# Raw weight staging split into four tagged slot groups, with the Winograd partial sums moved to the temporary pool

A Trainium2 kernel in Tile, reviewed for correctness before it was run.

## The reference

~~~python
import jax, jax.numpy as jnp
from jax import lax
import numpy as np
D_MODEL = 2048
BATCH = 1
SEQ = 256
DEPTH = 1
HEAD_DIM = 128
N_ATT_HEADS = D_MODEL // (2 * HEAD_DIM)
N_RET_HEADS = D_MODEL // (2 * HEAD_DIM)
D_ATT = N_ATT_HEADS * HEAD_DIM
D_RET = N_RET_HEADS * HEAD_DIM
D_MIX = D_ATT + D_RET
D_IN_PROJ = 3 * D_ATT + 4 * D_RET
DILATED_PATTERNS = ((128, 1), (512, 4), (2048, 16))
RET_CHUNK = 128
D_FF = -(-(8 * D_MODEL) // (3 * 256)) * 256
EPS = 1e-6
kernel_name = 'hybrid_dilated_attn_retention_block'
def rmsnorm(x, w):
    xf = x.astype(jnp.float32)
    xf = xf * lax.rsqrt(jnp.mean(xf * xf, axis=-1, keepdims=True) + EPS)
    return (xf * w.astype(jnp.float32)).astype(x.dtype)
def alibi_slopes(n_heads):
    return jnp.exp2(-8.0 * jnp.arange(1, n_heads + 1, dtype=jnp.float32) / n_heads)
def dilated_window_partial(q, k, v, slopes, window, dilation):
    B, H, S, Dh = q.shape
    half = window // (2 * dilation)
    blk = half
    L = S // dilation
    nb = -(-L // blk)
    Lp = nb * blk
    def to_sub(t):
        return t.reshape(B, H, L, dilation, Dh).transpose(0, 1, 3, 2, 4)
    qb = jnp.pad(to_sub(q), ((0, 0), (0, 0), (0, 0), (0, Lp - L), (0, 0)))
    qb = qb.reshape(B, H, dilation, nb, blk, Dh)
    def key_windows(t):
        tp = jnp.pad(to_sub(t), ((0, 0), (0, 0), (0, 0), (blk, Lp - L + blk), (0, 0)))
        tb = tp.reshape(B, H, dilation, nb + 2, blk, Dh)
        return jnp.concatenate([tb[:, :, :, :-2], tb[:, :, :, 1:-1], tb[:, :, :, 2:]], axis=4)
    kw = key_windows(k)
    vw = key_windows(v)
    s = jnp.einsum('bhrnqd,bhrnkd->bhrnqk', qb, kw) * (Dh ** -0.5)
    lq = jnp.arange(nb)[:, None] * blk + jnp.arange(blk)[None, :]
    lk = jnp.arange(nb)[:, None] * blk - blk + jnp.arange(3 * blk)[None, :]
    dist = jnp.abs(lq[:, :, None] - lk[:, None, :])
    valid = (dist <= half) & (lk[:, None, :] >= 0) & (lk[:, None, :] < L)
    bias = -slopes[:, None, None, None, None] * (dilation * dist).astype(jnp.float32)
    s = jnp.where(valid, s + bias, -jnp.inf)
    m = jnp.max(s, axis=-1)
    p = jnp.exp(s - m[..., None])
    den = jnp.sum(p, axis=-1)
    num = jnp.einsum('bhrnqk,bhrnkd->bhrnqd', p, vw)
    num = num.reshape(B, H, dilation, Lp, Dh)[:, :, :, :L].transpose(0, 1, 3, 2, 4).reshape(B, H, S, Dh)
    m = m.reshape(B, H, dilation, Lp)[..., :L].transpose(0, 1, 3, 2).reshape(B, H, S)
    den = den.reshape(B, H, dilation, Lp)[..., :L].transpose(0, 1, 3, 2).reshape(B, H, S)
    return num, m, den
def dilated_mixture_attention(q, k, v, slopes):
    q, k, v = (t.astype(jnp.float32) for t in (q, k, v))
    parts = [dilated_window_partial(q, k, v, slopes, w, d) for (w, d) in DILATED_PATTERNS]
    m_all = jnp.max(jnp.stack([p[1] for p in parts], axis=0), axis=0)
    num = 0.0
    den = 0.0
    for (n_i, m_i, d_i) in parts:
        w_i = jnp.exp(m_i - m_all)
        num = num + w_i[..., None] * n_i
        den = den + w_i * d_i
    return num / den[..., None]
def retention_direction(q, k, v, log_gamma, strict):
    B, H, S, Dh = q.shape
    C = RET_CHUNK
    nc = S // C
    idx = jnp.arange(C, dtype=jnp.float32)
    rel = idx[:, None] - idx[None, :]
    inside = (rel > 0) if strict else (rel >= 0)
    decay_mask = jnp.where(inside, jnp.exp(log_gamma[:, None, None] * jnp.maximum(rel, 0.0)), 0.0)
    q_dec = jnp.exp(log_gamma[:, None] * (idx + 1.0))[..., None]
    k_dec = jnp.exp(log_gamma[:, None] * (C - 1.0 - idx))[..., None]
    chunk_dec = jnp.exp(log_gamma * C)[:, None, None]
    def to_chunks(t):
        return t.reshape(B, H, nc, C, Dh).transpose(2, 0, 1, 3, 4)
    def step(state, qkv):
        qc, kc, vc = qkv
        inner = jnp.einsum('bhid,bhjd->bhij', qc, kc) * decay_mask
        o = jnp.einsum('bhij,bhjd->bhid', inner, vc) + jnp.einsum('bhid,bhde->bhie', qc * q_dec, state)
        state = state * chunk_dec + jnp.einsum('bhjd,bhje->bhde', kc * k_dec, vc)
        return state, o
    state0 = jnp.zeros((B, H, Dh, Dh), jnp.float32)
    _, o = lax.scan(step, state0, (to_chunks(q), to_chunks(k), to_chunks(v)))
    return o.transpose(1, 2, 0, 3, 4).reshape(B, H, S, Dh)
def bidirectional_retention(q, k, v, decay_fwd, decay_bwd):
    q, k, v = (t.astype(jnp.float32) for t in (q, k, v))
    q = q * (q.shape[-1] ** -0.5)
    lg_f = -jnp.exp(decay_fwd.astype(jnp.float32))
    lg_b = -jnp.exp(decay_bwd.astype(jnp.float32))
    o_f = retention_direction(q, k, v, lg_f, strict=False)
    flip = lambda t: jnp.flip(t, axis=2)
    o_b = flip(retention_direction(flip(q), flip(k), flip(v), lg_b, strict=True))
    return o_f + o_b
def setup_inputs(seed: int = 0) -> dict:
    key = jax.random.key(seed)
    ks = jax.random.split(key, 16)
    f32 = jnp.float32
    nrm = lambda k, shape, scale: jax.random.normal(k, shape, f32) * scale
    gain = lambda k, shape: 1.0 + 0.01 * jax.random.normal(k, shape, f32)
    base = np.log(-np.log(1.0 - 2.0 ** (-5.0 - np.arange(N_RET_HEADS)))).astype(np.float32)
    base = jnp.asarray(base)[None, :]
    return {
        'x': jax.random.normal(ks[0], (BATCH, SEQ, D_MODEL), f32),
        'norm_mix_w': gain(ks[1], (DEPTH, D_MODEL)),
        'w_in': nrm(ks[2], (DEPTH, D_MODEL, D_IN_PROJ), D_MODEL ** -0.5),
        'ret_decay_fwd': base + 0.05 * jax.random.normal(ks[3], (DEPTH, N_RET_HEADS), f32),
        'ret_decay_bwd': base + 0.05 * jax.random.normal(ks[4], (DEPTH, N_RET_HEADS), f32),
        'ret_norm_w': gain(ks[5], (DEPTH, D_RET)),
        'w_out': nrm(ks[6], (DEPTH, D_MIX, D_MODEL), D_MIX ** -0.5),
        'norm_ffn_w': gain(ks[7], (DEPTH, D_MODEL)),
        'w_gate': nrm(ks[8], (DEPTH, D_MODEL, D_FF), D_MODEL ** -0.5),
        'w_up': nrm(ks[9], (DEPTH, D_MODEL, D_FF), D_MODEL ** -0.5),
        'w_down': nrm(ks[10], (DEPTH, D_FF, D_MODEL), D_FF ** -0.5),
        'norm_final_w': gain(ks[11], (D_MODEL,)),
    }
def reference(x, norm_mix_w, w_in, ret_decay_fwd, ret_decay_bwd, ret_norm_w, w_out,
              norm_ffn_w, w_gate, w_up, w_down, norm_final_w):
    B, S, _ = x.shape
    slopes = alibi_slopes(N_ATT_HEADS)
    splits = [D_ATT, 2 * D_ATT, 3 * D_ATT, 3 * D_ATT + D_RET, 3 * D_ATT + 2 * D_RET, 3 * D_ATT + 3 * D_RET]
    def heads(t):
        return t.reshape(B, S, -1, HEAD_DIM).transpose(0, 2, 1, 3)
    def merge(t):
        return t.transpose(0, 2, 1, 3).reshape(B, S, -1)
    h = x
    for layer in range(DEPTH):
        n = rmsnorm(h, norm_mix_w[layer])
        proj = n @ w_in[layer]
        q_a, k_a, v_a, q_r, k_r, v_r, g_r = jnp.split(proj, splits, axis=-1)
        attn = dilated_mixture_attention(heads(q_a), heads(k_a), heads(v_a), slopes)
        ret = bidirectional_retention(heads(q_r), heads(k_r), heads(v_r),
                                      ret_decay_fwd[layer], ret_decay_bwd[layer])
        ret = ret * lax.rsqrt(jnp.mean(ret * ret, axis=-1, keepdims=True) + EPS)
        ret = merge(ret) * ret_norm_w[layer].astype(jnp.float32)
        ret = ret * jax.nn.silu(g_r.astype(jnp.float32))
        mixed = jnp.concatenate([merge(attn), ret], axis=-1).astype(x.dtype)
        h = h + mixed @ w_out[layer]
        n2 = rmsnorm(h, norm_ffn_w[layer])
        h = h + (jax.nn.silu(n2 @ w_gate[layer]) * (n2 @ w_up[layer])) @ w_down[layer]
    return rmsnorm(h, norm_final_w)
_drawn_inputs = setup_inputs
def setup_inputs(seed=0):
    import zlib
    import numpy as np
    out = dict(_drawn_inputs(seed))
    spreads = {}
    factors = {'norm_mix_w': 5.845, 'ret_norm_w': 8.0, 'norm_ffn_w': 8.0, 'norm_final_w': 5.812}
    for name, (base, spread) in spreads.items():
        noise = np.random.default_rng([zlib.crc32(name.encode()), seed]).standard_normal(out[name].shape)
        drawn = base * np.exp(spread * noise) if base else spread * noise
        out[name] = __import__('jax').numpy.asarray(drawn.astype(out[name].dtype))
    for name, factor in factors.items():
        out[name] = (out[name] * factor).astype(out[name].dtype)
    return out
~~~

## The kernel before

This version passed the check below.

~~~python
import math
from contextlib import ExitStack
import concourse.bass as bass
import concourse.tile as tile
from concourse import mybir
from concourse._compat import with_exitstack
from concourse.masks import make_identity
F32 = mybir.dt.float32
F32R = mybir.dt.float32r
AF = mybir.ActivationFunctionType
ALU = mybir.AluOpType
AX = mybir.AxisListType
P = 128
D = 2048
S = 256
DH = 128
NH = 8
FF = 5632
EPS = 1e-6
KT = D // P
CB = 256
PK = 8
PP = 4
NB = 512
SCALE = DH ** -0.5
NEG = -1e30
GROUPS = ((0, 4, 4), (4, 8, 4), (8, 11, 2))
AHEAD = 3
MAIN = "1a 5a H 2a C T 3a C 6a C 7a 1b C 4a 5b C 2b 6b C 7b M C C 3b 4b"
ORDERS = {
    "out0": "1a 5a 2a 3a S 6a 7a S 1b C 4a C 5b C 2b C 6b C 7b C M 3b C 4b C",
    "out1": "1a 5a 2a C T 3a C T C 6a C 7a 1b 4a C 5b 2b C 6b C 7b M C 3b 4b",
    "gu_first": "1a 5a 2a T 3a T 1b 5b 6a 7a C 4a C 2b C 6b C 7b C M C 3b C 4b C",
    "main": MAIN,
    "short": "1a 5a H 2a C T 3a C 6a C 7a C M C 4a C C C",
    "final": "1a 5a 2a C 3a C 6a C 7a M C 4a K K K K Z",
}
def pieces_of(n_k):
    return [(k, min(PP, n_k - k)) for k in range(0, n_k, PP)]
def steps_of(kind):
    out, k = [], 4 * sum(w[0] == "1" for w in ORDERS[kind].split())
    for w in ORDERS[kind].split():
        if w in "CK":
            out.append((w, k))
            k += 1
        elif w[0].isdigit():
            out.append((int(w[0]), "ab".index(w[1])))
        else:
            out.append((w, 0))
    return out
def tiles_of(kind):
    out = []
    for what, n in steps_of(kind):
        if what in ("C", "K"):
            out.append(n)
        else:
            out += [(n, r, c) for r, c in {1: [(0, 0), (0, 1), (1, 1)], 2: [(1, 0)]}.get(what, [])]
    return out
def kinds_gu():
    out = []
    for lo, hi, _ in GROUPS:
        out.append(["gu_first" if fb == 0 else "main" for fb in range(lo, hi)])
    return out
def kinds_dn():
    return [["short", "final"] if s == 2 else ["main", "main"] for _, _, s in GROUPS]
@with_exitstack
def encoder_layer(ctx: ExitStack, tc: tile.TileContext, xT, x, gains, gain_f, decay, tab, w_qk, w_in, w_st, y):
    nc = tc.nc
    const = ctx.enter_context(tc.tile_pool(name="const", bufs=1))
    rawp = ctx.enter_context(tc.tile_pool(name="rawp", bufs=9))
    wsp = ctx.enter_context(tc.tile_pool(name="wsp", bufs=5))
    actp = ctx.enter_context(tc.tile_pool(name="actp", bufs=24))
    resp = ctx.enter_context(tc.tile_pool(name="resp", bufs=4))
    tmp = ctx.enter_context(tc.tile_pool(name="tmp", bufs=7))
    psum = ExitStack()
    acc = psum.enter_context(tc.tile_pool(name="acc", bufs=3, space=bass.MemoryType.PSUM))
    psm = psum.enter_context(tc.tile_pool(name="psm", bufs=2, space=bass.MemoryType.PSUM))
    def atile(name):
        return actp.tile([P, 2, 2, S], F32R, tag="act", name=name)
    def ttile(name):
        return tmp.tile([P, 2, S], F32, tag="tmp", name=name)
    def ps2(name):
        return acc.tile([P, 2, 2 * S], F32, tag="acc", name=name)
    def ps1(name):
        return psm.tile([P, 2 * S], F32, tag="psm", name=name)
    def split(dst, src, eng=None):
        nc.scalar.activation(dst[:, :, 0, :], src, AF.Copy)
        (eng or nc.vector).tensor_tensor(dst[:, :, 1, :], src, dst[:, :, 0, :].bitcast(F32), op=ALU.subtract)
    def bc(r):
        return r.unsqueeze(1).to_broadcast([P, 2, S])
    def wtile(name):
        return wsp.tile([P, 4, 2, CB], F32R, tag="ws", name=name)
    def raw_tile(name):
        return rawp.tile([P, PP, CB], F32, tag="raw", name=name)
    def load_piece(src, n, name):
        raw = raw_tile(f"raw_{name}")
        nc.sync.dma_start(raw[:, :n, :], src)
        ws = wtile(f"ws_{name}")
        nc.scalar.activation(ws[:, :n, 0, :], raw[:, :n, :], AF.Copy)
        nc.vector.tensor_tensor(ws[:, :n, 1, :], raw[:, :n, :], ws[:, :n, 0, :].bitcast(F32), op=ALU.subtract)
        return [(ws, j) for j in range(n)]
    def mm_feature(ps, ws, a, first, last, begun=False):
        t, j = ws
        for f in range(2):
            start = first and not (begun and f == 0)
            nc.tensor.matmul(ps[:, f, :], t[:, j, 0, f * P:(f + 1) * P], a, start=start, stop=False)
            nc.tensor.matmul(ps[:, f, S:], t[:, j, 1, f * P:(f + 1) * P], a[:, 0, :], start=False, stop=last)
    def mm_token(ps, ws, a, first, last):
        t, j = ws
        for f in range(2):
            nc.tensor.matmul(ps[:, f, :], a[:, 0, f * P:(f + 1) * P], t[:, j, :, :], start=first, stop=False)
            nc.tensor.matmul(ps[:, f, CB:], a[:, 1, f * P:(f + 1) * P], t[:, j, 0, :], start=False, stop=last)
    def project(dram, a_tiles, name, by=mm_feature, ps=None, k=0, steps=()):
        ps = ps2(f"ps_{name}") if ps is None else ps
        steps = dict(steps)
        for src, n in dram:
            for ws in load_piece(src, n, f"{name}_{k}"):
                by(ps, ws, a_tiles[k], k == 0, k == len(a_tiles) - 1)
                k += 1
                if k in steps:
                    steps[k]()
        return ps
    def add_parts(out, ps, name, scale=None):
        c = ttile(f"c_{name}")
        nc.scalar.activation(c, ps[:, :, S:], AF.Copy)
        nc.vector.tensor_tensor(out, ps[:, :, :S], c, op=ALU.add)
    nw = const.tile([P, 2 * KT + NH], F32, name="nw")
    nc.scalar.dma_start(nw, gains)
    zero = actp.tile([P, 2 * S], F32R, tag="act", name="zero")
    nc.gpsimd.memset(zero.bitcast(F32), 0.0)
    ident = const.tile([P, P], F32, name="ident")
    make_identity(nc, ident)
    mean_d = const.tile([P, 1], F32, name="mean_d")
    nc.gpsimd.memset(mean_d, 1.0 / D)
    mean_h = const.tile([P, 1], F32, name="mean_h")
    nc.gpsimd.memset(mean_h, 1.0 / DH)
    mhalf = const.tile([P, 4], F32, name="mhalf")
    nc.gpsimd.memset(mhalf, -0.5)
    def sums_of(t, name):
        s = ttile(f"s_{name}")
        a11, a21, a12, a22 = (t[:, f, i * P:(i + 1) * P] for f in range(2) for i in range(2))
        s5, s2, s3, s4 = (s[:, f, i * P:(i + 1) * P] for f in range(2) for i in range(2))
        nc.gpsimd.tensor_tensor(s5, a22, a21, op=ALU.subtract)
        nc.gpsimd.tensor_tensor(s2, a11, s5, op=ALU.add)
        nc.gpsimd.tensor_tensor(s3, a11, a21, op=ALU.subtract)
        nc.gpsimd.tensor_tensor(s4, a12, s2, op=ALU.subtract)
        a = atile(f"sa_{name}")
        split(a, s)
        return a
    def rsqrt_cols(sq, mean, n, name):
        pm = ps1(f"pm_{name}")
        for i in range(n):
            nc.tensor.matmul(pm[:, i:i + 1], sq[:, i * P:(i + 1) * P], mean, start=True, stop=True)
        ms = tmp.tile([P, 4], F32, tag="ms", name=f"ms_{name}", bufs=2)
        nc.vector.tensor_scalar(ms[:, :n], pm[:, :n], EPS, None, op0=ALU.add)
        col = const.tile([P, n], F32, name=f"col_{name}")
        nc.gpsimd.tensor_tensor(col, ms[:, :n], mhalf[:, :n], op=ALU.pow)
        return col
    def on_rows(col, n, name):
        pr = ps1(f"pr_{name}")
        for i in range(n):
            nc.tensor.transpose(pr[:, i * P:(i + 1) * P], col[:, i:i + 1].to_broadcast([P, P]), ident)
        return pr[:, :n * P]
    def norm_cols(sq2, name):
        sq = tmp.tile([P, S], F32, tag="sq1", name=f"sq1_{name}", bufs=1)
        nc.gpsimd.tensor_tensor(sq, sq2[:, 0, :], sq2[:, 1, :], op=ALU.add)
        return rsqrt_cols(sq, mean_d, 2, name)
    def norm_rows(col, name):
        rr = const.tile([P, S], F32, name=f"rr_{name}")
        nc.vector.tensor_copy(rr, on_rows(col, 2, name))
        return rr
    def weigh_split(dst, src, w):
        for f in range(2):
            nc.scalar.activation(dst[:, f, 0, :], src[:, f, :], AF.Copy, scale=w[:, f:f + 1])
            nc.vector.scalar_tensor_tensor(
                dst[:, f, 1, :], src[:, f, :], w[:, f:f + 1], dst[:, f, 0, :].bitcast(F32),
                op0=ALU.mult, op1=ALU.subtract,
            )
    def sum_squares(accum, src, first, name):
        if first:
            nc.gpsimd.tensor_tensor(accum, src, src, op=ALU.mult)
        else:
            q = ttile(f"sq_{name}")
            nc.gpsimd.tensor_tensor(q, src, src, op=ALU.mult)
            nc.gpsimd.tensor_tensor(accum, accum, q, op=ALU.add)
    def block(w, b, n_k):
        return [(w[b][:, k * CB:(k + n) * CB].rearrange("p (k c) -> p k c", c=CB), n) for k, n in pieces_of(n_k)]
    xt, x4, n1 = [], [], []
    sq_x = const.tile([P, 2, S], F32, name="sq_x")
    firsts = [ps2(f"ps_first{i}") for i in range(2)]
    for i in range(8):
        nc.tensor.matmul(firsts[0][:, 0, :], zero[:, :P], zero, start=i == 0, stop=False)
    for c in range(KT // 2):
        if c % 2 == 0:
            x4.append(resp.tile([P, 2, 2, S], F32, tag="res", name=f"x_{c // 2}"))
        t = x4[-1][:, c % 2]
        nc.sync.dma_start(t, xT[c])
        xt.append(t)
        half = raw_tile(f"raw_first{c}")
        src = w_qk[c].rearrange("p (k c) -> p k c", c=CB)
        step = 4 if c else 2
        for k in range(0, 4, step):
            nc.sync.dma_start(half[:, k:k + step], src[:, k:k + step])
        a = atile(f"n1_{c}")
        if c == 0:
            nc.scalar.activation(a[:, 0, 0, :1], zero[:, :1].bitcast(F32), AF.Copy)
        weigh_split(a, t, nw[:, 2 * c:2 * c + 2])
        n1 += [a[:, f] for f in range(2)]
        ws = wtile(f"ws_first{c}")
        for k in range(0, 4, step):
            w, r = ws[:, k:k + step], half[:, k:k + step]
            nc.scalar.activation(w[:, :, 0, :], r, AF.Copy)
            nc.vector.tensor_tensor(w[:, :, 1, :], r, w[:, :, 0, :].bitcast(F32), op=ALU.subtract)
        for i in range(2):
            for f in range(2):
                mm_feature(firsts[i], (ws, 2 * i + f), n1[2 * c + f], c + f == 0, 2 * c + f == KT - 1, i == 0)
        sum_squares(sq_x, t, c == 0, f"x{c}")
    tabs = []
    dec = const.tile([P, 2 * NH], F32, name="dec")
    rates = const.tile([P, 2 * NH], F32, name="rates")
    r1 = []
    def load_tables():
        for i in range(2):
            t = rawp.tile([P, 2, 2, S], F32, tag="raw", name=f"tabs{i}")
            nc.sync.dma_start(t, tab[:, 2 * i:2 * i + 2])
            tabs.extend(t[:, u] for u in range(2))
        nc.sync.dma_start(dec, decay.partition_broadcast(P))
        nc.scalar.activation(rates, dec, AF.Exp)
    def in_block(sec, j, name, by=mm_feature, steps=()):
        if j == 0 and sec < 2:
            return firsts[sec]
        return project(block(w_in, sec * 4 + j, KT), n1, name, by, steps=steps)
    def sum_parts(sec, j, name, steps=()):
        ps = in_block(sec, j, name, steps=steps)
        t = ttile(f"t_{name}")
        add_parts(t, ps, name)
        return t
    def norm_split(t, name):
        nc.gpsimd.tensor_tensor(t, t, bc(r1[1]), op=ALU.mult)
        a = atile(name)
        split(a, t)
        return a
    def feature_parts(sec, j, name, steps=()):
        return norm_split(sum_parts(sec, j, name, steps), name)
    def token_parts(sec, j, name, steps=()):
        ps = in_block(sec, j, name, mm_token, steps)
        t = ttile(f"t_{name}")
        c = ttile(f"c_{name}")
        for i in range(2):
            nc.scalar.activation(c[:, i, :], ps[:, i, CB:], AF.Copy, scale=r1[0][:, i:i + 1])
            nc.vector.scalar_tensor_tensor(
                t[:, i, :], ps[:, i, :CB], r1[0][:, i:i + 1], c[:, i, :], op0=ALU.mult, op1=ALU.add
            )
        a = atile(name)
        split(a, t)
        return a
    def halves(ps):
        return ps.rearrange("p (i t) -> p i t", i=2)
    def scores(q, k, f, name):
        ps = halves(ps1(f"ps_{name}"))
        for i in range(2):
            qh, ql = (q[:, f, u, i * P:(i + 1) * P] for u in range(2))
            nc.tensor.matmul(ps[:, i, :], qh, k[:, f, 0, :], start=True, stop=False)
            nc.tensor.matmul(ps[:, i, :], qh, k[:, f, 1, :], start=False, stop=False)
            nc.tensor.matmul(ps[:, i, :], ql, k[:, f, 0, :], start=False, stop=True)
        return ps
    def mix_values(v, pp, name):
        ps = halves(ps1(f"ps_{name}"))
        for f, p in enumerate(pp):
            for i in range(2):
                vh, vl = (v[:, i, u, f * P:(f + 1) * P] for u in range(2))
                nc.tensor.matmul(ps[:, f, :], vh, p[:, i, 0, :], start=i == 0, stop=False)
                nc.tensor.matmul(ps[:, f, :], vh, p[:, i, 1, :], start=False, stop=False)
                nc.tensor.matmul(ps[:, f, :], vl, p[:, i, 0, :], start=False, stop=i == 1)
        return ps
    mixed, mixed_sums = [None] * (KT // 2), []
    todo = []
    def next_step():
        if todo:
            todo.pop(0)()
    def attention(j):
        steps = {}
        if j:
            q = feature_parts(0, j, f"qa{j}", {PK: next_step})
            next_step()
            k = feature_parts(1, j, f"ka{j}", {PK: next_step})
            next_step()
        else:
            t0 = [sum_parts(i, 0, f"{'qk'[i]}a0") for i in range(2)]
            def norms():
                load_tables()
                r1.append(norm_cols(sq_x, "x"))
            def norm_first():
                nonlocal q, k
                r1.append(norm_rows(r1[0], "x"))
                q, k = (norm_split(t0[i], f"{'qk'[i]}a0") for i in range(2))
            q = k = None
            steps = {4: norms, PK: norm_first}
        ss = []
        def score():
            for f in range(2):
                h = 2 * j + f
                bias = ttile(f"ab{h}")
                nc.gpsimd.tensor_scalar(bias, tabs[0], -(2.0 ** -(h + 1)), 0.0, op0=ALU.mult, op1=ALU.add)
                nc.gpsimd.tensor_tensor(bias, bias, tabs[1], op=ALU.add)
                ps = scores(q, k, f, f"sa{h}")
                s = ttile(f"s{h}")
                nc.vector.scalar_tensor_tensor(s, ps, SCALE, bias, op0=ALU.mult, op1=ALU.add)
                st = tmp.tile([P, 6], F32, tag="st", name=f"st{h}", bufs=4)
                nc.vector.tensor_reduce(st[:, 0:2], s, axis=AX.X, op=ALU.max, negate=True)
                for i in range(2):
                    nc.scalar.activation(
                        s[:, i, :], s[:, i, :], AF.Exp, bias=st[:, i:i + 1], accum_out=st[:, 2 + i:3 + i]
                    )
                nc.vector.reciprocal(st[:, 4:6], st[:, 2:4])
                for i in range(2):
                    nc.vector.tensor_scalar(s[:, i, :], s[:, i, :], st[:, 4 + i:5 + i], None, op0=ALU.mult)
                ss.append(s)
        steps[KT if j == 0 else PK] = score
        v = token_parts(2, j, f"va{j}", steps)
        pp = []
        def turn():
            for f in range(2):
                pt = halves(ps1(f"pt{2 * j + f}"))
                for i in range(2):
                    for u in range(2):
                        nc.tensor.transpose(
                            pt[:, i, u * P:(u + 1) * P], ss[f][:, u, i * P:(i + 1) * P], ident
                        )
                a = atile(f"p{2 * j + f}")
                split(a, pt)
                pp.append(a)
        def mix():
            ps = mix_values(v, pp, f"oa{j}")
            o = ttile(f"om{j}")
            nc.scalar.activation(o, ps, AF.Copy)
            mixed[j] = atile(f"ma{j}")
            split(mixed[j], o)
            mixed_sums.append(sums_of(o, f"ma{j}"))
        todo.extend([turn, mix])
    def retention(j):
        q = feature_parts(3, j, f"qr{j}", {PK: next_step})
        next_step()
        k = feature_parts(4, j, f"kr{j}", {PK: next_step})
        next_step()
        pp = []
        def score():
            for f in range(2):
                h = 2 * j + f
                d = ttile(f"d{h}")
                nc.gpsimd.tensor_scalar(d, tabs[2], rates[:, h:h + 1], 0.0, op0=ALU.mult, op1=ALU.add)
                nc.vector.scalar_tensor_tensor(
                    d, tabs[3], rates[:, NH + h:NH + h + 1], d, op0=ALU.mult, op1=ALU.add
                )
                nc.scalar.activation(d, d, AF.Exp)
                ps = scores(k, q, f, f"sr{h}")
                nc.vector.scalar_tensor_tensor(d, ps, SCALE, d, op0=ALU.mult, op1=ALU.mult)
                a = atile(f"r{h}")
                split(a, d)
                pp.append(a)
        v = token_parts(5, j, f"vr{j}", {12: score})
        o = ttile(f"ort{j}")
        sq = ttile(f"orq{j}")
        def mix():
            ps = mix_values(v, pp, f"or{j}")
            nc.scalar.activation(o, ps, AF.Copy)
            nc.gpsimd.tensor_tensor(sq, o, o, op=ALU.mult)
        ps = in_block(6, j, f"gr{j}", steps={12: mix})
        g = ttile(f"g{j}")
        add_parts(g, ps, f"gr{j}")
        nc.gpsimd.tensor_tensor(g, g, bc(r1[1]), op=ALU.mult)
        nc.scalar.activation(g, g, AF.Silu)
        cols = []
        def measure():
            cols.append(rsqrt_cols(sq.rearrange("p f t -> p (f t)"), mean_h, 4, f"r{j}"))
        def close():
            nc.vector.tensor_tensor(o, o, halves(on_rows(cols[0], 4, f"r{j}")), op=ALU.mult)
            for f in range(2):
                w = nw[:, 2 * KT + 2 * j + f:2 * KT + 2 * j + f + 1]
                nc.vector.scalar_tensor_tensor(o[:, f], o[:, f], w, g[:, f], op0=ALU.mult, op1=ALU.mult)
            mixed[NH // 2 + j] = atile(f"mr{j}")
            split(mixed[NH // 2 + j], o)
        todo.extend([measure, close])
    for j in range(NH // 2):
        attention(j)
    for j in range(NH // 2):
        retention(j)
    psum.close()
    psm = ctx.enter_context(tc.tile_pool(name="banks", bufs=8, space=bass.MemoryType.PSUM))
    ht = []
    for j in range(4):
        ht.append(resp.tile([P, 2, NB], F32, tag="res", name=f"ht{j}"))
        nc.sync.dma_start(ht[j], x[j])
    queue, later = {}, []
    def ch_ins(ins):
        if ins.engine in queue:
            tc.add_manual_dep(
                ins, queue[ins.engine].name,
                mybir.DependencyInfo(mybir.DependencyClass.NoSync, mybir.DependencyReason.DATA), reason="stream",
            )
        queue[ins.engine] = ins
    def ch(ins):
        ch_ins(ins.ins)
    def in_stream(step):
        traced = nc.cur_bb.bb.instructions
        n = len(traced)
        step()
        for ins in list(traced[n:]):
            ch_ins(ins)
    def copy(out, src, func=AF.Copy, **kw):
        ch(nc.scalar.activation(out, src, func, **kw))
    def tt(out, x, y, op):
        ch(nc.vector.tensor_tensor(out, x, y, op=op))
    def halved(to, src):
        copy(to[:, :, 0, :], src)
        tt(to[:, :, 1, :], src, to[:, :, 0, :].bitcast(F32), ALU.subtract)
    def plus(out, other):
        ch(nc.gpsimd.dma_start(
            out.rearrange("p n c -> p (n c)"), other.rearrange("p n c -> p (n c)"), accum_op=ALU.add
        ))
    def pair_sums(t, name):
        s = ttile(f"s_{name}")
        a11, a21, a12, a22 = (t[:, f, i * P:(i + 1) * P] for f in range(2) for i in range(2))
        s5, s2, s3, s4 = (s[:, f, i * P:(i + 1) * P] for f in range(2) for i in range(2))
        for out, p, q, op in ((s5, a22, a21, ALU.subtract), (s2, a11, s5, ALU.add),
                              (s3, a11, a21, ALU.subtract), (s4, a12, s2, ALU.subtract)):
            ch(nc.gpsimd.tensor_tensor(out, p, q, op=op))
        a = atile(f"sa_{name}")
        later.append(lambda: halved(a, s))
        return a
    flat = "p f t -> p (f t)"
    tiles = iter([w_st[i] for i in range(w_st.shape[0])])
    stream = []
    class Block:
        def __init__(self, name, kind, a, sa, end, hooks=(), wide=True):
            self.name, self.a, self.sa, self.end, self.hooks = name, a, sa, end, {k: list(v) for k, v in dict(hooks).items()}
            self.wide, self.banks, self.raws, self.begun, self.left, self.kept = wide, {}, {}, set(), {}, []
            self.steps = steps_of(kind)
            for what, n in self.steps:
                for r in {"C": (2, 3, 4, 8), "K": (2, 3), "Z": ()}.get(what, (what,) if isinstance(what, int) else ()):
                    self.left[r] = self.left.get(r, 0) + (3 if what in ("C", "K") else 6)
                if what == "K":
                    for r in (4, 8):
                        self.left[r] += 3
            stream.extend((self, what, n) for what, n in self.steps)
        def bank(self, r):
            if r not in self.banks:
                self.banks[r] = ps1(f"p{r}_{self.name}")
            return self.banks[r]
        def three(self, r, x, w):
            for u, v in ((0, 0), (0, 1), (1, 0)):
                self.left[r] -= 1
                ch(nc.tensor.matmul(self.bank(r), x[u], w[v], start=r not in self.begun, stop=self.left[r] == 0))
                self.begun.add(r)
        def done(self, *rs):
            for r in rs:
                if self.left[r] == 0:
                    i, n = {2: (0, 0), 3: (0, 1), 4: (1, 0), 8: (1, 1)}[r]
                    self.end(self, i, n, self.banks[r])
                    self.left[r] = -1
        def quarter(self, src, q):
            f, i = divmod(q, 2)
            return [src[:, f, u, i * P:(i + 1) * P] for u in range(2)]
        def load(self):
            raw = rawp.tile([P, 2, NB], F32, tag="raw", name=f"raw_{self.name}")
            nc.sync.dma_start(raw, next(tiles).rearrange("p (n c) -> p n c", c=NB))
            return raw
        def halve(self, raw):
            ws = wsp.tile([P, 2, 2, NB], F32R, tag="ws", name=f"ws_{self.name}")
            halved(ws, raw)
            return ws
        def prepare(self, what, m):
            if what == "C":
                return self.halve(self.load())
            if what == "K":
                raw = self.load()
                out = []
                for n in range(2):
                    ws = actp.tile([P, 2, NB], F32R, tag="act", name=f"wl_{m}_{n}")
                    copy(ws[:, 0], raw[:, n])
                    tt(ws[:, 1], raw[:, n], ws[:, 0].bitcast(F32), ALU.subtract)
                    out.append(ws)
                return out
            if what == 1:
                r11, r12, r22 = self.load(), self.load(), self.load()
                ws = self.halve(r11)
                t1 = rawp.tile([P, 2, NB], F32, tag="raw", name=f"t_{self.name}")
                tt(t1, r11, r12, ALU.add)
                plus(r12, r22)
                for r, t in ((5, t1), (6, t1), (7, r12), (3, r22)):
                    self.raws[m, r] = t
                return ws
            if what == 2:
                self.raws[m, 2] = self.raws[m, 4] = self.load()
            ws = self.halve(self.raws[m, what])
            if what == 5:
                tt(self.raws[m, 5], self.raws[m, 5], self.raws[m, 3], ALU.add)
            elif what == 2:
                plus(self.raws[m, 2], self.raws[m, 6])
            return ws
        def classical(self, ws, k, i, n):
            self.three((2, 3, 4, 8)[2 * i + n], self.quarter(self.a[k // 2], 2 * (k % 2) + i), ws[n])
        def run(self, what, m, ws):
            if what == "M":
                self.mid()
            elif what == "C":
                for i in range(2):
                    for n in range(2):
                        self.classical([[ws[:, q, v] for v in range(2)] for q in range(2)], m, i, n)
                self.done(2, 3, 4, 8)
            elif what == "K":
                self.kept.append((m, [[w[:, v] for v in range(2)] for w in ws]))
                for n in range(2):
                    self.classical(self.kept[-1][1], m, 0, n)
                self.done(2, 3)
            elif what == "Z":
                for n in range(2):
                    for k, w in self.kept:
                        self.classical(w, k, 1, n)
                    self.done((4, 8)[n])
            elif isinstance(what, int):
                src, q = {1: (self.a, 0), 2: (self.a, 2), 3: (self.sa, 3), 4: (self.a, 3),
                          5: (self.sa, 0), 6: (self.sa, 1), 7: (self.sa, 2)}[what]
                for u in range(2):
                    self.three(what, self.quarter(src[2 * m + u], q), [ws[:, u, v] for v in range(2)])
                if what in (2, 3, 4):
                    self.done(what)
            elif self.hooks.get(what):
                self.hooks[what].pop(0)()
        def mid(self):
            b = self.banks
            if self.wide:
                self.parts = [rawp.tile([P, 2, NB], F32, tag="raw", name=f"part{n}_{self.name}") for n in range(2)]
                (p1, u), (w, z) = ((t[:, 0], t[:, 1]) for t in self.parts)
            else:
                p1, u, w, z = (ttile(f"part{n}_{self.name}").rearrange(flat) for n in range(4))
            self.share = {(0, 0): p1, (1, 0): u, (0, 1): w, (1, 1): z}
            v = ttile(f"v_{self.name}").rearrange(flat)
            copy(p1, b[1])
            tt(v, p1, b[6], ALU.subtract)
            ch(nc.vector.scalar_tensor_tensor(w, b[5], -1.0, v, op0=ALU.mult, op1=ALU.subtract))
            tt(u, b[7], v, ALU.add)
            tt(z, w, b[7], ALU.subtract)
            if self.wide == "first":
                self.add_parts()
        def add_parts(self):
            for n in range(2):
                plus(self.into[n], self.parts[n])
    def turn(t, name, dst, w=None, sums=None):
        for p in range(2):
            pt = halves(ps1(f"pt_{name}{p}"))
            for f in range(2):
                for i in range(2):
                    ch(nc.tensor.transpose(pt[:, f, i * P:(i + 1) * P], t(i)[:, (2 * p + f) * P:(2 * p + f + 1) * P], ident))
            a = atile(f"{name}_{p}")
            c = len(dst)
            dst.append(a)
            if sums is not None:
                o = ttile(f"o_{name}{p}")
                if w is None:
                    copy(o, pt)
                else:
                    for f in range(2):
                        copy(o[:, f], pt[:, f], scale=w[:, 2 * c + f:2 * c + f + 1])
                halved(a, o)
                sums.append(pair_sums(o, f"{name}_{p}"))
            elif w is None:
                halved(a, pt)
            else:
                for f in range(2):
                    g = w[:, 2 * c + f:2 * c + f + 1]
                    copy(a[:, f, 0, :], pt[:, f, :], scale=g)
                    ch(nc.vector.scalar_tensor_tensor(
                        a[:, f, 1, :], pt[:, f, :], g, a[:, f, 0, :].bitcast(F32), op0=ALU.mult, op1=ALU.subtract
                    ))
    n2, n2_sums = [], []
    sums_h = const.tile([P, 2, 4], F32, name="sums_h")
    sums_y = const.tile([P, 2, 4], F32, name="sums_y")
    r2 = const.tile([P, 2], F32, name="r2")
    facs = const.tile([P, 2], F32, name="facs")
    def square(sums, q, i):
        o = ttile(f"q{q}_{i}").rearrange(flat)
        copy(o, ht[q][:, i], AF.Square, accum_out=sums[:, i, q:q + 1])
    def factor(f, sums):
        ch(nc.vector.tensor_reduce(f, sums, axis=AX.X, op=ALU.add))
        ch(nc.vector.tensor_scalar(f, f, 1.0 / D, EPS, op0=ALU.mult, op1=ALU.add))
        ch(nc.gpsimd.tensor_tensor(f, f, mhalf[:, :f.shape[1]], op=ALU.pow))
    def end_out(block, i, n, bank):
        o = block.into[n][:, i]
        tt(o, bank, o, ALU.add)
        later.append(lambda: square(sums_h, block.q + n, i))
    def turn_n2(j):
        turn(lambda i: ht[j][:, i], f"n2_{j}", n2, nw[:, KT:2 * KT], n2_sums if j < 2 else None)
    for nb in range(2):
        b = Block(f"o{nb}", f"out{nb}", mixed, mixed_sums, end_out,
                  {"S": [lambda: in_stream(next_step)] * 2} if nb == 0 else {"T": [lambda j=j: turn_n2(j) for j in range(2)]}, "first")
        b.q, b.into = 2 * nb, ht[2 * nb:2 * nb + 2]
    def end_gu(block, i, n, bank):
        tt(block.share[i, n], bank, block.share[i, n], ALU.add)
    def gate(block):
        if block.first:
            factor(r2, sums_h)
        for i in range(2):
            g = block.share[i, 0]
            copy(g, g, AF.Silu, scale=r2[:, i:i + 1])
        for i in range(2):
            g = block.share[i, 0]
            ch(nc.vector.scalar_tensor_tensor(g, block.share[i, 1], r2[:, i:i + 1], g, op0=ALU.mult, op1=ALU.mult))
    gl = []
    def load_gain():
        for i in range(2):
            t = actp.tile([P, 2, NB], F32, tag="act", name=f"gl{i}")
            nc.sync.dma_start(
                t, gain_f[i * 2 * NB:(i + 1) * 2 * NB].partition_broadcast(P).rearrange("p (n c) -> p n c", c=NB)
            )
            gl.append(t)
    def end_dn(block, i, n, bank):
        o = block.into[n][:, i]
        tt(o, bank, o, ALU.add)
        block.ended += 1
        if not block.last:
            if block.ended == 4:
                block.add_parts()
            return
        if block.q == 0:
            later.append(lambda: square(sums_y, n, i))
            later.append(lambda: tt(o, o, gl[0][:, n], ALU.mult))
            return
        square(sums_y, block.q + n, i)
        if n == 1:
            f = facs[:, i:i + 1]
            factor(f, sums_y[:, i])
            for n in range(2):
                o = ht[n][:, i]
                copy(o, o, scale=f)
                nc.scalar.dma_start(y[i][:, n * NB:(n + 1) * NB], o)
                o = ht[2 + n][:, i]
                ch(nc.vector.scalar_tensor_tensor(o, o, f, gl[1][:, n], op0=ALU.mult, op1=ALU.mult))
                nc.sync.dma_start(y[i][:, (2 + n) * NB:(3 + n) * NB], o)
    for g, (lo, hi, s) in enumerate(GROUPS):
        h2, s2 = [], []
        hooks = {}
        for fb, kind in zip(range(lo, hi), kinds_gu()[g]):
            if fb == 0:
                hooks = {"T": [lambda: turn_n2(2), lambda: turn_n2(3)]}
            b = Block(f"gu{fb}", kind, n2, n2_sums, end_gu, hooks, False)
            b.first = fb == 0
            def turn_h(b=b, h2=h2, s2=s2, keep=2 * (fb - lo) < s, fb=fb):
                turn(lambda i: b.share[i, 0], f"h2_{fb}", h2, sums=s2 if keep else None)
            hooks = {"H": [lambda b=b: gate(b)], "T": [turn_h]}
        last = g == len(GROUPS) - 1
        for nb, kind in enumerate(kinds_dn()[g]):
            if last and nb == 0:
                hooks["H"] = [lambda h=hooks["H"][0]: (h(), load_gain())]
            b = Block(f"d{g}_{nb}", kind, h2, s2, end_dn, hooks, "first" if last else True)
            b.q, b.into, b.last, b.ended = 2 * nb, ht[2 * nb:2 * nb + 2], last, 0
            hooks = {}
    work = [i for i, (_, what, _) in enumerate(stream) if what in ("C", "K") or isinstance(what, int)]
    ready, done = {}, 0
    for i, (b, what, m) in enumerate(stream):
        done += i in work
        for k in work[:done + AHEAD]:
            if k >= i and k not in ready:
                c, w, n = stream[k]
                ready[k] = c.prepare(w, n)
        b.run(what, m, ready.get(i))
        if i in work and later:
            later.pop(0)()
    assert not later
def _tables(np):
    t = np.arange(S)[:, None]
    s = np.arange(S)[None, :]
    away = np.abs(t - s)
    count = (away <= 64).astype(np.int64) + (away % 4 == 0) + (away % 16 == 0)
    lnc = np.where(count > 0, np.log(np.maximum(count, 1)), NEG)
    ahead = -np.maximum(s - t, 0)
    behind = -np.maximum(t - s, 0)
    full = np.stack([away, lnc, ahead, behind]).astype(np.float32)
    return np.ascontiguousarray(full.reshape(4, 2, P, S).transpose(2, 0, 1, 3))
def kernel(**inputs):
    import numpy as np
    import concourse.bacc as bacc
    from concourse.bass_utils import run_bass_kernel_spmd as run
    def blocked(w):
        k, n = w.shape
        return w.reshape(k // P, P, n // CB, CB).transpose(2, 1, 0, 3).reshape(n // CB, P, k // P * CB)
    def by_feature(w):
        return np.ascontiguousarray(w.reshape(-1, P).T)
    g = {k: np.asarray(v) for k, v in inputs.items()}
    w_st = []
    def stream(kind, w):
        for key in tiles_of(kind):
            if isinstance(key, tuple):
                m, r, c = key
                w_st.append(w[2 * m:2 * m + 2, r, :, c].transpose(1, 0, 2))
            else:
                w_st.append(w[key // 2, key % 2])
    out = g["w_out"][0].reshape(-1, 2, P, 2, 2, NB)
    for nb in range(2):
        stream(f"out{nb}", out[:, :, :, nb])
    gate_up = np.stack([g[n][0].reshape(-1, 2, P, FF // NB, NB) for n in ("w_gate", "w_up")], 4)
    down = g["w_down"][0].reshape(-1, 2, P, 2, 2, NB)
    for (lo, hi, _), gus, dns in zip(GROUPS, kinds_gu(), kinds_dn()):
        for fb, kind in zip(range(lo, hi), gus):
            stream(kind, gate_up[:, :, :, fb])
        for nb, kind in enumerate(dns):
            stream(kind, down[2 * lo:2 * hi, :, :, nb])
    w_in = np.ascontiguousarray(blocked(g["w_in"][0]))
    arrays = {
        "xT": np.ascontiguousarray(g["x"][0].T.reshape(KT // 2, 2, P, S).transpose(0, 2, 1, 3)),
        "x": np.ascontiguousarray(g["x"][0].reshape(2, P, 4, NB).transpose(2, 1, 0, 3)),
        "gains": np.concatenate(
            [by_feature(g[n][0]) for n in ("norm_mix_w", "norm_ffn_w", "ret_norm_w")], 1
        ),
        "gain_f": g["norm_final_w"],
        "decay": np.concatenate([g["ret_decay_fwd"][0], g["ret_decay_bwd"][0]]),
        "tab": _tables(np),
        "w_qk": np.ascontiguousarray(
            w_in[[0, 4]].reshape(2, P, KT // 2, 2 * CB).transpose(2, 1, 0, 3).reshape(KT // 2, P, 4 * CB)
        ),
        "w_in": w_in,
        "w_st": np.stack(w_st).reshape(-1, P, 2 * NB),
    }
    nc = bacc.Bacc("TRN2", target_bir_lowering=False, num_devices=1)
    args = [nc.dram_tensor(f"in_{k}", a.shape, F32, kind="ExternalInput").ap() for k, a in arrays.items()]
    out = nc.dram_tensor("out_y", (2, P, D), F32, kind="ExternalOutput").ap()
    with tile.TileContext(nc) as tc:
        encoder_layer(tc, *args, out)
    r = run(nc, [{f"in_{k}": a for k, a in arrays.items()}], core_ids=[0])
    return r.results[0]["out_y"].reshape(1, S, D)
~~~

## The change

The nine interchangeable 4 KiB staging slots are divided by role: streamed C and r11 tiles, r22 and r21 tiles, r12 tiles, and the running sum t1. Each kind of operand then recycles its own slots and does not queue behind tiles with other lifetimes. The projection phase rotates through the same slots by a fixed pattern and keeps the two table tiles in "12" and "t". The four partial sums made in `mid` now always live in the temporary pool and are added to the residual by four per-slice accumulating DMAs.

~~~diff
--- before.py
+++ after.py
@@ -66,9 +66,9 @@
 @with_exitstack
 def encoder_layer(ctx: ExitStack, tc: tile.TileContext, xT, x, gains, gain_f, decay, tab, w_qk, w_in, w_st, y):
     nc = tc.nc
     const = ctx.enter_context(tc.tile_pool(name="const", bufs=1))
-    rawp = ctx.enter_context(tc.tile_pool(name="rawp", bufs=9))
+    rawp = ctx.enter_context(tc.tile_pool(name="rawp", bufs=1))
     wsp = ctx.enter_context(tc.tile_pool(name="wsp", bufs=5))
     actp = ctx.enter_context(tc.tile_pool(name="actp", bufs=24))
     resp = ctx.enter_context(tc.tile_pool(name="resp", bufs=4))
     tmp = ctx.enter_context(tc.tile_pool(name="tmp", bufs=7))
@@ -89,10 +89,16 @@
     def bc(r):
         return r.unsqueeze(1).to_broadcast([P, 2, S])
     def wtile(name):
         return wsp.tile([P, 4, 2, CB], F32R, tag="ws", name=name)
-    def raw_tile(name):
-        return rawp.tile([P, PP, CB], F32, tag="raw", name=name)
+    homes = {"c": 3, "22": 3, "12": 2, "t": 1}
+    turns = []
+    def raw_tile(name, home=None):
+        if home is None:
+            if not turns:
+                turns.extend(["c", "22", "c", "22", "12", "c", "22"])
+            home = turns.pop(0)
+        return rawp.tile([P, PP, CB], F32, tag=f"raw{home}", name=name, bufs=homes[home])
     def load_piece(src, n, name):
         raw = raw_tile(f"raw_{name}")
         nc.sync.dma_start(raw[:, :n, :], src)
         ws = wtile(f"ws_{name}")
@@ -220,9 +226,9 @@
     rates = const.tile([P, 2 * NH], F32, name="rates")
     r1 = []
     def load_tables():
         for i in range(2):
-            t = rawp.tile([P, 2, 2, S], F32, tag="raw", name=f"tabs{i}")
+            t = raw_tile(f"tabs{i}", ("12", "t")[i]).rearrange("p (a b) c -> p a b c", a=2)
             nc.sync.dma_start(t, tab[:, 2 * i:2 * i + 2])
             tabs.extend(t[:, u] for u in range(2))
         nc.sync.dma_start(dec, decay.partition_broadcast(P))
         nc.scalar.activation(rates, dec, AF.Exp)
@@ -414,11 +420,11 @@
     def halved(to, src):
         copy(to[:, :, 0, :], src)
         tt(to[:, :, 1, :], src, to[:, :, 0, :].bitcast(F32), ALU.subtract)
     def plus(out, other):
-        ch(nc.gpsimd.dma_start(
-            out.rearrange("p n c -> p (n c)"), other.rearrange("p n c -> p (n c)"), accum_op=ALU.add
-        ))
+        if len(out.shape) == 3:
+            out, other = (t.rearrange("p n c -> p (n c)") for t in (out, other))
+        ch(nc.gpsimd.dma_start(out, other, accum_op=ALU.add))
     def pair_sums(t, name):
         s = ttile(f"s_{name}")
         a11, a21, a12, a22 = (t[:, f, i * P:(i + 1) * P] for f in range(2) for i in range(2))
         s5, s2, s3, s4 = (s[:, f, i * P:(i + 1) * P] for f in range(2) for i in range(2))
@@ -460,39 +466,41 @@
                     self.left[r] = -1
         def quarter(self, src, q):
             f, i = divmod(q, 2)
             return [src[:, f, u, i * P:(i + 1) * P] for u in range(2)]
-        def load(self):
-            raw = rawp.tile([P, 2, NB], F32, tag="raw", name=f"raw_{self.name}")
+        def raw(self, home):
+            return raw_tile(f"raw{home}_{self.name}", home).rearrange("p (n k) c -> p n (k c)", n=2)
+        def load(self, home):
+            raw = self.raw(home)
             nc.sync.dma_start(raw, next(tiles).rearrange("p (n c) -> p n c", c=NB))
             return raw
         def halve(self, raw):
             ws = wsp.tile([P, 2, 2, NB], F32R, tag="ws", name=f"ws_{self.name}")
             halved(ws, raw)
             return ws
         def prepare(self, what, m):
             if what == "C":
-                return self.halve(self.load())
+                return self.halve(self.load("c"))
             if what == "K":
-                raw = self.load()
+                raw = self.load("c")
                 out = []
                 for n in range(2):
                     ws = actp.tile([P, 2, NB], F32R, tag="act", name=f"wl_{m}_{n}")
                     copy(ws[:, 0], raw[:, n])
                     tt(ws[:, 1], raw[:, n], ws[:, 0].bitcast(F32), ALU.subtract)
                     out.append(ws)
                 return out
             if what == 1:
-                r11, r12, r22 = self.load(), self.load(), self.load()
+                r11, r12, r22 = (self.load(h) for h in ("c", "12", "22"))
                 ws = self.halve(r11)
-                t1 = rawp.tile([P, 2, NB], F32, tag="raw", name=f"t_{self.name}")
+                t1 = self.raw("t")
                 tt(t1, r11, r12, ALU.add)
                 plus(r12, r22)
                 for r, t in ((5, t1), (6, t1), (7, r12), (3, r22)):
                     self.raws[m, r] = t
                 return ws
             if what == 2:
-                self.raws[m, 2] = self.raws[m, 4] = self.load()
+                self.raws[m, 2] = self.raws[m, 4] = self.load("22")
             ws = self.halve(self.raws[m, what])
             if what == 5:
                 tt(self.raws[m, 5], self.raws[m, 5], self.raws[m, 3], ALU.add)
             elif what == 2:
@@ -528,13 +536,9 @@
             elif self.hooks.get(what):
                 self.hooks[what].pop(0)()
         def mid(self):
             b = self.banks
-            if self.wide:
-                self.parts = [rawp.tile([P, 2, NB], F32, tag="raw", name=f"part{n}_{self.name}") for n in range(2)]
-                (p1, u), (w, z) = ((t[:, 0], t[:, 1]) for t in self.parts)
-            else:
-                p1, u, w, z = (ttile(f"part{n}_{self.name}").rearrange(flat) for n in range(4))
+            p1, u, w, z = (ttile(f"part{n}_{self.name}").rearrange(flat) for n in range(4))
             self.share = {(0, 0): p1, (1, 0): u, (0, 1): w, (1, 1): z}
             v = ttile(f"v_{self.name}").rearrange(flat)
             copy(p1, b[1])
             tt(v, p1, b[6], ALU.subtract)
@@ -543,10 +547,10 @@
             tt(z, w, b[7], ALU.subtract)
             if self.wide == "first":
                 self.add_parts()
         def add_parts(self):
-            for n in range(2):
-                plus(self.into[n], self.parts[n])
+            for (i, n), t in self.share.items():
+                plus(self.into[n][:, i], t)
     def turn(t, name, dst, w=None, sums=None):
         for p in range(2):
             pt = halves(ps1(f"pt_{name}{p}"))
             for f in range(2):
~~~

## The check

The check is the build for the chip, then a run in the instruction-level simulator with its race detector on. The run must end, and the outputs must be finite and agree with the reference within bounds. The ways it can end:

A. it passes
B. a data race: two accesses to the same memory (SBUF, PSUM or DRAM) that nothing orders, a PSUM bank conflict among them
C. a semaphore race: a wait that different increments can meet, or an increment or clear that is not ordered with a wait and can change what the wait sees
D. deadlock or hang: instructions wait on each other for ever, whether the build finds the cycle, the simulator stops, or the run times out
E. NaN or inf turns up in an output or on the way
F. wrong values: finite, but they differ from the reference by more than the check allows
G. a read of memory that was never written or still holds another tile's data, or an access out of bounds
H. the build refuses the kernel: no space, an operand or instruction that the hardware rules do not allow, or a check of the builder such as low-precision accumulation
I. the chip stops the program with an error

## The review, before the run

**Slot lifetimes in the stream, by tag (highest risk).** In this phase `ch` chains every instruction to the previous one on the same engine. A slot must therefore be freed by work that comes earlier in that order. Prepares run in the order of the words in `ORDERS`; `AHEAD` only brings them forward.

- **`rawc`, 3 slots.** C and K tiles are read only by their own split, r11 tiles by their own split and by the `tt` that writes t1 in the same prepare. Safe.
- **`raw22`, 3 slots.** r22 lives from 1 to 3, and r21 from 2 to 4. In `gu_first`, r22a is freed at 3a. After that r21a and r22b overlap, and r21b follows 4a. At most two are live, so three slots suffice in every order.
- **`raw12`, 2 slots.** r12 lives from 1 to 7. `gu_first` runs 1b before 7a, so two are live at once, which fits exactly.
- **`rawt`, 1 slot.** t1 is written at 1, read and updated at 5, read by `plus` at 2, and read last at 6: `for r, t in ((5, t1), (6, t1), ...)`. One slot requires 6a to come before 1b.
  - `out0`, `out1` and MAIN all place 6a before 1b. `short` and `final` have no 1b.
  - `gu_first` is `"1a 5a 2a T 3a T 1b 5b 6a 7a C 4a ..."`. Here 1b and 5b come before 6a, so two t1 tiles must be live together.

**The cycle in block gu0.**
1. Prepare 1b issues `tt(t1, r11, r12, ALU.add)`, the first write of the second t1. It needs the only `rawt` slot.
2. That slot is released only after every accessor of the first t1, including the `halve(self.raws[0, 6])` of 6a.
3. The VectorE subtract of 6a is chained behind the `tt` of 1b. The ScalarE copy of 6a is chained behind the copy of 5b, which reads the second t1.
4. So the write waits for 6a, and 6a waits for the write on both engines.

The scheduler cannot move 6a forward, because `ch_ins` records the ordering as dependencies. The old pool of nine shared slots gave the second t1 another slot, so the same order worked there. Slot allocation should stop when the kernel is built.

**Projection phase.** The rotation uses c three times, 22 three times and 12 once. `tabs0` holds one of two `raw12` slots and leaves one for the rotation. `tabs1` holds `rawt` until the last retention score, before the stream's first t1. Safe.

**Temporary pool, 7 slots.** `mid` holds four partials plus `v`, five in total.
- In "first" blocks, `add_parts` runs at once and the partials are freed once the DMAs land.
- In ordinary down blocks the partials live until `ended == 4`, with no `turn` between.
- Gate and transpose of the previous gu block finish long before the next `M`.

No cycle found.

**Shapes and views.** `[P, 4, 256]` is viewed as `[P, 2, 512]` or `[P, 2, 2, 256]`, both contiguous. `self.into[n][:, i]` and the flattened temporary tile are both `[P, 512]`. The new `len(out.shape) == 3` test leaves these 2-D views alone. The order of `next(tiles)` is unchanged (r11, r12, r22, then r21). No leftover use of `self.parts`.

**Accumulating DMAs.** The four writes go to disjoint slices, and Tile orders them against `tt(o, bank, o)`. As the Trainium skill's DMA page says, nothing protects bytes between an accumulate's read and its write, so this ordering is needed; the tracked accesses supply it. The issue stays on GpSimd, as accumulation requires.

**PSUM and numerics.** Banks, start flags and arithmetic are untouched. SBUF use for staging is still nine slots of 4 KiB.

**Least trust:** `homes = {..., "t": 1}` together with the `gu_first` order.

A 2%, B 1%, C 0.5%, D 94%, E 0.3%, F 0.7%, G 0.5%, H 0.9%, I 0.1%

Forecast: D.

## The result

The version deadlocked.

~~~text
DeadlockException: Deadlock detected!
Tile raw12_gu1_4450 (needed by I-4451, InstDMACopy from kernel.py::474) is waiting for a slot of tag 'raw12' of pool 'rawp' (bufs=2); all of that tag's slots are held by raw12_gu0_4098, raw12_gu0_4166.
Tile rawc_gu0_4306 (needed by I-4307, InstDMACopy from kernel.py::474) is waiting for a slot of tag 'rawc' of pool 'rawp' (bufs=3); all of that tag's slots are held by rawc_gu0_4164, rawc_gu0_4253, rawc_gu0_4274.
Tile raw22_gu1_4452 (needed by I-4453, InstDMACopy from kernel.py::474) is waiting for a slot of tag 'raw22' of pool 'rawp' (bufs=3); all of that tag's slots are held by raw22_gu0_4137, raw22_gu0_4168, raw22_gu0_4286.
Tile rawt_gu0_4173 (needed by I-4174, InstTensorTensor from kernel.py::419) is waiting for a slot of tag 'rawt' of pool 'rawp' (bufs=1); all of that tag's slots are held by rawt_gu0_4105.
If the tiles on a line above must be live at the same time, raise bufs= for their tag or give some of them another tag.
  line 731, in kernel: with tile.TileContext(nc) as tc:
~~~

## The repair

A later version passed the same check. Against the failing version:

~~~diff
--- before.py
+++ after.py
@@ -30,7 +30,7 @@
 ORDERS = {
     "out0": "1a 5a 2a 3a S 6a 7a S 1b C 4a C 5b C 2b C 6b C 7b C M 3b C 4b C",
     "out1": "1a 5a 2a C T 3a C T C 6a C 7a 1b 4a C 5b 2b C 6b C 7b M C 3b 4b",
-    "gu_first": "1a 5a 2a T 3a T 1b 5b 6a 7a C 4a C 2b C 6b C 7b C M C 3b C 4b C",
+    "gu_first": "1a 5a 2a T 3a T 6a 7a 1b C 4a 5b C 2b C 6b C 7b C M C C 3b C 4b",
     "main": MAIN,
     "short": "1a 5a H 2a C T 3a C 6a C 7a C M C 4a C C C",
     "final": "1a 5a 2a C 3a C 6a C 7a M C 4a K K K K Z",
~~~

## Why

**The fault.** The change gives the t1 sums their own tag with a single slot: `homes = {"c": 3, "22": 3, "12": 2, "t": 1}`, taken by `t1 = self.raw("t")`. One slot is enough only if a block has finished with its first t1 before it writes its second. Block gu0 uses `gu_first`, whose order is `"1a 5a 2a T 3a T 1b 5b 6a 7a ..."`. It does not meet that condition.

**Code order.** `prepare` runs in the order of the words.
- Word 1a creates the first t1. Words 5a and 2a use it, and its last reader is `self.halve(self.raws[m, what])` in word 6a.
- Word 1b writes the second t1 with `tt(t1, r11, r12, ALU.add)`.
- The waiter (1b) thus comes before the holder's last read (6a).

Gu0 has two words of type 1, so it makes exactly two `rawt` tiles. The holder `rawt_gu0_4105` is the first and the waiter `rawt_gu0_4173` the second. I-4174, an InstTensorTensor, is the sum that needs the slot.

**The cycle.** I-4174 waits for every accessor of the first t1, including the copy and subtract of 6a. `ch_ins` ties each instruction handed to it to the previous such one on its engine. The VectorE subtract of 6a is therefore behind I-4174. The ScalarE copy of 6a is behind the copy of 5b, which reads the second t1. Neither can move forward.

**The other three lines of the message** follow from this one. Loads in `load` use `nc.sync.dma_start` without `ch`, so they ran ahead until their slots were full.
- `raw12` holds the two r12 tiles of gu0. The first is freed only by 7a, which lies behind 6a in the chains.
- `rawc_gu0_4164` is the second r11, which I-4174 itself has yet to read.
- `raw22` holds r21a, r22b and r21b. They wait for 4a, 3b and 4b, all later in the chains.

The earlier version used the same order and passed. Its nine shared slots let the second t1 take a slot other than the first one's.

**The repair.** It changes only the `gu_first` string, to `"1a 5a 2a T 3a T 6a 7a 1b C 4a 5b ..."`. With 6a before 1b, the last readers of the first t1 precede the second t1's write in both engine chains, and one slot suffices. The other orders with a 1b already had this property. The overlapping lifetime is gone and the slot count is unchanged, so this is a cure. The later version passed.

Moving 7a ahead of 1b also leaves only one r12 live at a time in code order. By lifetime, the two `raw12` slots would have held both. By the code, the later place of 5b is not needed to break the cycle once 6a stands before 1b, and the rearranged C, 3b and 4b words play no part in it. The string still holds eight C words, and the host packs `w_st` from the same `ORDERS`, so the tile order stays matched.

**Not settled.** Moving 6a alone is not run. Keeping the old order with `"t": 2` is not run either; whether SBUF has room for another 4 KiB slot is not shown.

## On a chip

The fault never reaches a chip, because the build stops at `with tile.TileContext(nc) as tc:` and produces no program. If such a program were emitted with these waits, it would hang: the Trainium skill's page on PSUM says the ScalarE and VectorE queues are strict FIFO, so the subtract of 6a could never pass the sum that waits for it. That second statement is reasoned from the code and that page and is not run.

## The review in hindsight

The review was right in both the letter and the mechanism. The deciding step was to list the first write and last read of each tag and hold them against every string in `ORDERS`. For `rawt` this gave the test "One slot requires 6a to come before 1b", and only `gu_first` failed it.

The second deciding step was to ask whether the scheduler could escape by running 6a early. The review closed this by quoting `ch_ins` and following both engines: the subtract of 6a behind the sum of 1b, and the copy of 6a behind the copy of 5b. The tool's `rawt` line names exactly that waiter and that holder.

The review judged `raw12` and `raw22` sufficient, yet the message lists both as full, along with `rawc`. This is no contradiction. The loads, which the review's sentence that `ch` chains every instruction leaves out, ran ahead until those slots were full, and the holders are freed by the blocked sum itself or by work that lies behind it. The repaired version passes with the same counts for all four tags.

## What to carry to other kernels

When a shared pool is split into tags by role, write down the first write and last read of each role and count the live tiles in every instruction order the kernel uses, not only the main one. A slot count that fits most orders can fail in one special first block. Check also whether manual order dependencies stop the scheduler from running the releasing work early. In a deadlock message, look for the line whose holder is released only by work ordered behind its own waiter; lines from loads that ran ahead are often consequences.
